# A change to a kernel

A Trainium2 kernel in Tile. Each change is traced through the code before it is run; then its result is given, and at the end why.

## The inputs

From the reference program:

~~~python
D_MODEL = 1024
BATCH = 1
SEQ = 1024
DEPTH = 1
CHUNK = 64
D_MIX = D_MODEL
GLA_W = D_MIX // 2
GLA_HEADS = 4
GLA_DV = GLA_W // GLA_HEADS
GLA_DK = GLA_DV // 2
GLA_QK_W = GLA_HEADS * GLA_DK
GLA_GATE_RANK = 16
GLA_GATE_TAU = 16.0
HGRN_W = D_MIX // 4
HGRN_HEADS = 4
HGRN_DV = HGRN_W // HGRN_HEADS
HGRN_DK = 64
HGRN_QK_W = HGRN_HEADS * HGRN_DK
SB_W = D_MIX - GLA_W - HGRN_W
SB_HEADS = 4
SB_DH = SB_W // SB_HEADS
SB_BLOCK = 128
IN_WIDTHS = (GLA_QK_W, GLA_QK_W, GLA_W, GLA_GATE_RANK, GLA_W,
             HGRN_QK_W, HGRN_QK_W, HGRN_W, HGRN_W,
             SB_W, SB_W, SB_W, SB_W)
D_IN = sum(IN_WIDTHS)
EPS = 1e-6
ATT_HEADS = 8
ATT_KV_HEADS = 2
ATT_HEAD_DIM = 64
ATT_GROUP = ATT_HEADS // ATT_KV_HEADS
WINDOW = 128
BLOCK = 128
ML_HEADS = 4
ML_HEAD_DIM = 128
ML_CHUNK = 64
CONV_WIDTH = 4
MEM_LEN = 256
X_HEADS = 4
X_HEAD_DIM = 128
N_GROUPS = 4
EXPERTS_PER_GROUP = 8
N_EXPERTS = N_GROUPS * EXPERTS_PER_GROUP
TOP_K = 2
D_EXPERT = 512
MOE_BLOCK = 128
def setup_inputs(seed=0):
    out = dict(first_inputs(seed))
    for name, value in second_inputs(seed + 1).items():
        if name != "x":
            out[name + "_2"] = value
    return out
def setup_inputs(seed=0):
    import zlib
    import numpy as np
    out = dict(_drawn_inputs(seed))
    spreads = {}
    factors = {'b_gla_gate': 3.055,
     'conv_b_2': 7.19,
     'norm_att_out_2': 3.36,
     'norm_ml_out_2': 3.345,
     'norm_cross_2': 8.0,
     'norm_mem_2': 8.0,
     'b_router_group_2': 30.904,
     'b_router_expert_2': 40.912,
     'norm_final_2': 7.913,
     'norm_ffn_2': 8.0}
    for name, (base, spread) in spreads.items():
        noise = np.random.default_rng([zlib.crc32(name.encode()), seed]).standard_normal(out[name].shape)
        drawn = base * np.exp(spread * noise) if base else spread * noise
        out[name] = __import__('jax').numpy.asarray(drawn.astype(out[name].dtype))
    for name, factor in factors.items():
        out[name] = (out[name] * factor).astype(out[name].dtype)
    return out
~~~

## The kernel

This version passes the check below. Parts that the changes do not touch are left out, as marked.

~~~python
import math
from contextlib import ExitStack
import concourse.bass as bass
import concourse.tile as tile
from concourse import mybir
from concourse._compat import with_exitstack
from concourse.masks import make_identity
F32 = mybir.dt.float32
F32R = mybir.dt.float32r
I32 = mybir.dt.int32
U8 = mybir.dt.uint8
BF16 = mybir.dt.bfloat16
# ... lines 13 to 17 left out
S = 1024
D = 1024
# ... lines 20 to 29 left out
):
    nc = tc.nc
    pe, act, dve, pool, sp = nc.tensor, nc.scalar, nc.vector, nc.gpsimd, nc.sync
    def A(o, i, f, **kw):
        act.activation(out=o, in_=i, func=f, **kw)
    def TT(o, a, b, op, eng=None):
        (eng or dve).tensor_tensor(out=o, in0=a, in1=b, op=op)
# ... lines 37 to 41 left out
    def STT(o, a, s, b, op0, op1, **kw):
        dve.scalar_tensor_tensor(out=o, in0=a, scalar=s, in1=b, op0=op0, op1=op1, **kw)
    MUL, ADD, SUB, MAX, MIN, POW = (
        ALU.mult, ALU.add, ALU.subtract, ALU.max, ALU.min, ALU.pow)
# ... lines 46 to 67 left out
    def vec_cols(v, n, eng=None):
        a = col(n)
        (eng or sp).dma_start(out=a, in_=v.rearrange("(k p) -> p k", p=128))
# ... lines 71 to 77 left out
    def split(hi, lo, src, scale=None):
# ... lines 79 to 84 left out
    def slab(parts, k, n):
        raw = wp.tile([128, 1024], F32, name="raw", tag="raw", bufs=2)
# ... lines 87 to 92 left out
        p_, s_ = (wp, 2) if len(wps) == 1 or n_w[0] % 3 < 2 else (wps[1], 1)
        n_w[0] += 1
        hi = p_.tile([128, 1024], F32R, name="whi", tag="whi", bufs=s_)
        lo = p_.tile([128, 1024], F32R, name="wlo", tag="wlo", bufs=s_)
# ... lines 97 to 111 left out
    def proj_fm(hT, parts, n=128, k=8):
# ... lines 113 to 117 left out
    def proj_tm(hT, w, c0, done, kk=8, n=256, bk=None):
# ... lines 119 to 122 left out
        def part(j, k0):
            o = os_[j]
            for k in range(k0, k0 + step):
                for a in range(2):
                    ts_ = slice((2 * j + a) * 128, (2 * j + a + 1) * 128)
                    hi, lo = ws[k // step]
# ... lines 129 to 162 left out
        A(r, ms, AF.Ln, bias=epsc[0:o.shape[0]])
        A(r, r, AF.Exp, scale=-0.5)
# ... lines 165 to 169 left out
        A(junk, xt, AF.Square, scale=float(n) ** -0.5, accum_out=ss)
# ... lines 171 to 173 left out
    def feat(srcs, scale=None, bias=None, n=HALF, ks=range(8)):
        out_ = []
        for k in ks:
# ... lines 177 to 179 left out
            hi, lo = fslice(n)
# ... lines 181 to 190 left out
    def mix2_rows(h):
        xr = load_rows(u_d, h)
        for t, xt in enumerate(xr):
# ... lines 194 to 197 left out
    def cross_rows(h):
        xr = load_rows(x2_d, h)
        for t, xt in enumerate(xr):
            TS(xt, xt, rms[:, 1, 4 * h + t:4 * h + t + 1], MUL)
        return xr
    def rows_of(h, t, n=1):
        return slice(h * HALF + t * 128, h * HALF + (t + n) * 128)
    def load_rows(src, h, n=4, tag="xt", bufs=4, p=None, after=None):
        xr = []
        for t in range(n):
            xt = (p or nx).tile([128, D], F32, name=tag, tag=tag, bufs=bufs)
# ... lines 209 to 214 left out
    def resid_out(h, yT, w, kk, src, dst, kind, mul=None, pre=None, wide=None):
        sq = st.tile([128, 4, 4], F32, name="sqs", tag="sqs", bufs=2)
        rest_ = []
        for n in range(4):
            cs_ = slice(n * 256, (n + 1) * 256)
# ... lines 220 to 283 left out
    A(cs, cs, AF.Ln, bias=1.0)
    A(cs, cs, AF.Exp, scale=-1.0)
# ... lines 286 to 290 left out
    G = 2
    wl_raw = wp.tile([128, 1024], F32, name="raw", tag="raw", bufs=2)[:, 0:128].rearrange("p (k n) -> p k n", k=8)
# ... lines 293 to 317 left out
    def ada_gate():
        for n in range(2):
# ... lines 320 to 323 left out
            for k0 in range(0, 8, 2):
                raw = wp.tile([128, 1024], F32, name="raw", tag="raw", bufs=2)
# ... lines 326 to 332 left out
    with ExitStack() as ad_stack:
# ... lines 334 to 336 left out
        for g in range(G):
            was.append([])
            for i in range(8):
                raw = adp.tile([128, 2, 1024 // G], F32, name="wa", tag="wa", bufs=8 * G)
# ... lines 341 to 353 left out
        for k in range(8):
# ... lines 355 to 371 left out
            hi, lo = fslice()
# ... lines 373 to 390 left out
        with tc.high_priority(offset=800):
# ... lines 392 to 396 left out
    def gla_levels(key, h, q, k, sp_, v, dv, cexp, write):
# ... lines 398 to 468 left out
        TT(d.rearrange("p (c t) -> p c t", t=128), P3, P3[:, :, 127:128].to_broadcast([128, 4, 128]), SUB, eng=pool)
        kd = a1.tile([128, HALF], F32, name="kd", tag="kp", bufs=2)
        A(kd, d, AF.Exp, scale=cexp)
        TT(kd, k, kd, MUL)
        qs = a1.tile([128, HALF], F32, name="qs", tag="E", bufs=3)
        A(qs, P, AF.Exp, scale=-cexp)
        TT(qs, q, qs, MUL)
        dec = a1.tile([128, 4], F32, name="dec", tag="dec", bufs=2)
        A(dec, P[:, 127::128], AF.Exp, scale=-cexp)
# ... lines 478 to 481 left out
        A(kt.rearrange("p c d -> p (c d)"), o, AF.Copy)
# ... lines 483 to 487 left out
        before = []
        for ch in range(4):
            s0 = states.get(key)
            before.append(s0)
# ... lines 492 to 497 left out
            else:
                STT(s1, s0, dec[:, ch:ch + 1], up[:, ch, 0:dv], MUL, ADD)
            states[key] = s1
        def last():
            ov = atb2()[:, :, 0:4 * dv].rearrange("p h (c n) -> p h c n", c=4)
            for ch in range(4):
                for hh in range(2):
                    r = slice(64 * hh, 64 * hh + 64)
# ... lines 506 to 512 left out
    def norm_out(y, ov, f0, dv, gated):
        ss = st.tile([128, 8], F32, name="ss8", tag="ss4", bufs=4)
        for hh in range(2):
            sq = st.tile([128, 512], F32, name="sq", tag="ft", bufs=2)
            A(sq[:, 0:4 * dv], ov[:, hh].rearrange("p c n -> p (c n)"), AF.Square, scale=float(dv) ** -0.5)
# ... lines 518 to 524 left out
        for hh in range(2):
            for ch in range(4):
                yv = y[:, ch, f0 + hh * dv:f0 + (hh + 1) * dv]
                STT(yv, ov[:, hh, ch], ss[:, 4 * hh + ch:4 * hh + ch + 1], yv, MUL, MUL)
    def silu(o, src, mul=False):
# ... lines 530 to 534 left out
        else:
            A(o, src, AF.Copy)
        A(ev, ev, AF.Exp)
        A(ev, ev, AF.Ln, bias=1.0)
        A(ev, ev, AF.Exp, scale=-1.0)
# ... lines 540 to 542 left out
    def memory_rows():
        nmm = vec_cols(norm_mem_2[0], 8)
        mr = load_rows(mem_2[0], 0, 2)
        for xt in mr:
            r = rstd_of(xt, D, junk_tile())
            TS(xt, xt, r, MUL)
        for k in range(8):
# ... lines 550 to 553 left out
            mT.append((t[:, 0], t[:, 1]))
    def memory_out(i, t):
        sp.dma_start(out=mem_d[i], in_=t.bitcast(F32))
# ... lines 557 to 567 left out
    def first_mixer(h, hT, ahead):
# ... lines 569 to 572 left out
        def values(c0):
            v = a1.tile([128, 4, 256], F32, name="vv", tag="vv", bufs=2)
            proj_tm(hT, w_in[0], c0, lambda i, b: A(v[:, 2 * i:2 * i + 2], b, AF.Copy))
# ... lines 576 to 594 left out
        A(lrs, lr[0:32], AF.Copy)
        sps = []
        for pr in range(2):
# ... lines 598 to 600 left out
            s_ = a1.tile([128, HALF], F32, name="sp", tag="sp", bufs=2)
# ... lines 602 to 604 left out
            STT(s_, g, nbg[:, pr:pr + 1], e, ADD, MAX)
            sps.append(s_)
        qc = a1.tile([128, 2, HALF], F32, name="qc", tag="qc", bufs=1)
        for j in range(2):
            fm(2576 + 128 * j, lambda b, j=j: A(qc[:, j], b, AF.Copy, scale=0.125))
            fm(2832 + 128 * j, lambda b, j=j: A(kc_full[:, j, h * HALF:(h + 1) * HALF], b, AF.Copy))
        proj_tm(hT, w_in[0], 3088, lambda i, b: A(vc_full[:, 4 * h + 2 * i:4 * h + 2 * i + 2], b, AF.Copy))
        y_sb = ytile()
        for t in range(4):
            with tc.high_priority(offset=0):
# ... lines 615 to 617 left out
                for pr in range(2):
                    carry = [None, None]
                    for s0 in range((n // 4) * 4, -1, -4):
                        ns = min(4, n + 1 - s0)
                        w = ns * 128
                        for hh in range(2):
                            r = slice(64 * hh, 64 * hh + 64)
# ... lines 625 to 629 left out
                            A(z[:, 0:w], zp[:, 0:w], AF.Copy)
                            if s0 + ns - 1 == n:
                                dg = slice(w - 128, w)
# ... lines 633 to 636 left out
                            TT(cu[:, 0:w], z[:, 0:w], e[:, 0:w], SUB, eng=pool)
# ... lines 638 to 646 left out
                            TT(z[:, 0:w], z[:, 0:w], cu[:, 0:w], SUB, eng=pool)
# ... lines 648 to 658 left out
                A(y_sb[:, t], os_[:, 0:256], AF.Copy)
        def qk(c0, c1):
            q = a1.tile([128, HALF], F32, name="q", tag="q", bufs=2)
            k = a1.tile([128, HALF], F32, name="k", tag="k", bufs=2)
            fm(c0, lambda b: A(q, b, AF.Copy, scale=0.125))
            fm(c1, lambda b: A(k, b, AF.Copy))
# ... lines 665 to 679 left out
        def qk_b(pr):
# ... lines 681 to 683 left out
            s_ = a1.tile([128, HALF], F32, name="sp", tag="sp", bufs=2)
            def forget(b):
                e = a1.tile([128, HALF], F32, name="spe", tag="E", bufs=3)
                d = a1.tile([128, HALF], F32, name="spx", tag="d", bufs=2)
                A(k, b, AF.Copy)
                TS(e, b, -1.0, MUL, 40.0, MIN)
                A(e, e, AF.Exp)
                A(d, e, AF.Ln, scale=lb[:, pr:pr + 1], bias=1.0)
                A(e, e, AF.Ln, bias=1.0)
                STT(s_, k, -1.0, e, MUL, MAX)
                STT(k, k, -1.0, s_, MUL, SUB)
# ... lines 695 to 728 left out
    def second_rows():
        xt = load_rows(x[0], 1)
        for x_ in xt:
            r = rstd_of(x_, D, junk_tile())
            TS(x_, x_, r, MUL)
        return xt
    yT = first_mixer(0, hT0, early(second_rows, scale=scc, bias=shc))
    sp.dma_start(out=fnw, in_=final_norm_w.partition_broadcast(128))
    for a_, v_ in ((nmx, norm_mix_2), (ncr, norm_cross_2)):
        sp.dma_start(out=a_, in_=v_[0].rearrange("(k p) -> p k", p=128))
# ... lines 739 to 741 left out
    yT = first_mixer(1, hT, early(lambda: mix2_rows(0), scale=nmx))
# ... lines 743 to 749 left out
    wps.append(mkpool("wp2", wp2_stack))
    x3_d = tc.dram_tile([S, D], F32)
# ... lines 752 to 754 left out
    sp.dma_start(out=nco[:, 0:4], in_=norm_att_out_2[0].rearrange("(k p) -> p k", p=128))
    sp.dma_start(out=nco[:, 4:8], in_=norm_ml_out_2[0].rearrange("(k p) -> p k", p=128))
    cvb = vec_cols(conv_b_2[0], 8)
    cvw = a2.tile([128, 4, 8], F32, name="cvw")
    for j in range(4):
        sp.dma_start(out=cvw[:, j], in_=conv_w_2[0, j].rearrange("(k p) -> p k", p=128))
    bgt = col(1)
    pool.memset(bgt, 0.0)
    sp.dma_start(out=bgt[0:4], in_=b_gates_2[0, 0:4].rearrange("(p o) -> p o", o=1))
    sp.dma_start(out=bgt[32:36], in_=b_gates_2[0, 4:8].rearrange("(p o) -> p o", o=1))
    sinks = col(8)
    sp.dma_start(out=sinks, in_=att_sinks_2[0].partition_broadcast(128))
    wg = a2.tile([128, 8, 64], F32R, name="wg")
    wgl = a2.tile([128, 8, 64], F32R, name="wgl")
    wg_raw = wp.tile([128, 1024], F32, name="raw", tag="raw", bufs=2)[:, 0:512].rearrange("p (k n) -> p k n", k=8)
    pool.memset(wg_raw, 0.0)
    sp.dma_start(out=wg_raw[:, :, 0:4], in_=kview(w_in_2[0])[:, :, 2816:2820])
    sp.dma_start(out=wg_raw[:, :, 32:36], in_=kview(w_in_2[0])[:, :, 2820:2824])
# ... lines 773 to 791 left out
    def first_norm(h):
        def pre(xp, t, cs_):
            for a in range(2):
                STT(xp[:, a], xp[:, a], rms[:, 0, 4 * h + t + a:4 * h + t + a + 1], fnw[:, cs_], MUL, MUL)
        return pre
    pools = {}
    def mt(shape, name, tag, bufs, dt=F32):
        return pools["mix"].tile(shape, dt, name=name, tag=tag, bufs=bufs)
    def mlstm(h, hT, y, yT, ahead):
# ... lines 801 to 813 left out
        A(e, e, AF.Ln, bias=1.0)
# ... lines 815 to 823 left out
        for nm, r_ in (("B", B), ("A", Ar)):
            rowc[nm] = a2.tile([4, 1], F32, name="rc" + nm, tag="rc" + nm, bufs=2)
            pool.tensor_copy(out=rowc[nm], in_=r_[:, HALF - 1:HALF])
# ... lines 827 to 834 left out
        A(ct, o[:, 0:256].rearrange("p (c n) -> p c n", c=4), AF.Copy)
        v = mt([128, 4, 4, 129], "mv", "mv", 1)
        pool.memset(v[:, :, :, 128:129], 1.0)
        for j in range(2):
            proj_tm(hT, w_in_2[0], 1792 + 256 * j,
                    lambda i, b, j=j: [A(v[:, 2 * i + t, 2 * j:2 * j + 2, 0:128], b[:, t].rearrange(
                        "p (h n) -> p h n", h=2), AF.Copy) for t in range(2)])
# ... lines 842 to 847 left out
        def conv(f, dst):
            b = proj_fm(hT, [win[:, :, 768 + 128 * f:768 + 128 * f + 128]])
            raw = mt([128, HALF + 3], "cr", "cr", 2)
            pool.tensor_copy(out=raw[:, 0:3], in_=hist[:, f])
            A(raw[:, 3:], b, AF.Copy)
            pool.tensor_copy(out=hist[:, f], in_=raw[:, HALF:HALF + 3])
            acc = mt([128, HALF], "ca", "ca", 2)
            A(acc, raw[:, 0:HALF], AF.Identity, scale=cvw[:, 0, f:f + 1], bias=cvb[:, f:f + 1])
            for j in range(1, 4):
                STT(acc, raw[:, j:j + HALF], cvw[:, j, f:f + 1], acc, MUL, ADD)
            e_ = mt([128, HALF], "ce", "ce", 1)
            TS(e_, acc, -1.0, MUL, 40.0, MIN, eng=pool)
            A(e_, e_, AF.Exp)
            A(e_, e_, AF.Ln, bias=1.0)
            A(e_, e_, AF.Exp, scale=-1.0)
            TT(dst, acc, e_, MUL, eng=pool)
        def step_a(hd, q, k):
# ... lines 865 to 871 left out
            for ch in range(4):
                cs_ = slice(ch * 128, (ch + 1) * 128)
                A(dt[:, ch], bc[:, cs_], AF.Exp, scale=-1.0, bias=acol[:, ch:ch + 1])
                A(qf[:, cs_], bc[:, cs_], AF.Exp, scale=-1.0, bias=aend[:, hd, ch:ch + 1])
# ... lines 876 to 883 left out
            for ch in range(4):
                cs_ = slice(ch * 128, (ch + 1) * 128)
                pe.matmul(out=sc[:, cs_], lhsT=k[:, cs_], rhs=q[:, cs_], start=True, stop=True)
            p_ = mt([128, 4, 128], "mp", "mp", 2)
            TT(p_, sc.rearrange("p (c t) -> p c t", c=4), dt, MUL)
# ... lines 889 to 892 left out
            return p_, kt, qf, wk
        def step_b(hd, p_, kt, qf, wk):
# ... lines 895 to 899 left out
            for ch in range(4):
                u = up[ch // 2][:, (ch % 2) * 129:(ch % 2) * 129 + 129]
                s0 = ml_state[hd]
                before.append(s0)
# ... lines 904 to 906 left out
                else:
                    STT(s1, s0, wk[:, 4 + ch:5 + ch], u, MUL, ADD)
                ml_state[hd] = s1
            for a in range(2):
                ov = bank("ml", 2)
                for ch in (2 * a, 2 * a + 1):
                    cs_ = slice(ch * 128, (ch + 1) * 128)
                    o = ov[:, (ch % 2) * 129:(ch % 2) * 129 + 129]
                    s0 = before[ch]
                    pe.matmul(out=o, lhsT=p_[:, ch], rhs=v[:, ch, hd], start=True, stop=s0 is None)
                    if s0 is not None:
                        pe.matmul(out=o, lhsT=qf[:, cs_], rhs=s0, start=False, stop=True)
# ... lines 919 to 927 left out
        def ogate(i, b, j):
# ... lines 929 to 932 left out
            A(e_, e_, AF.Exp, scale=-1.0)
            yv = y[:, 2 * i:2 * i + 2, 512 + 256 * j:768 + 256 * j]
            TT(yv, yv, e_, MUL)
        def step_d(hd):
            hs = slice(512 + hd * 128, 512 + hd * 128 + 128)
            sq = st.tile([128, 4, 128], F32, name="sq", tag="ft", bufs=2)
            A(sq, y[:, :, hs], AF.Square, scale=float(128) ** -0.5)
# ... lines 940 to 962 left out
    def window(h, hT, y, yT):
        win = kview(w_in_2[0])
        hs = slice(h * HALF, (h + 1) * HALF)
        q = mt([128, 4, HALF], "wq", "wq", 1)
        for j in range(4):
            A(q[:, j], proj_fm(hT, [win[:, :, 64 * j:64 * j + 64], win[:, :, 256 + 64 * j:256 + 64 * j + 64]]),
              AF.Copy, scale=0.125)
        A(k_full[:, hs], proj_fm(hT, [win[:, :, 512:640]]), AF.Copy)
        vt = mt([128, HALF], "vt", "ca", 2)
        A(vt, proj_fm(hT, [win[:, :, 640:768]]), AF.Copy)
# ... lines 973 to 975 left out
        for t in range(4):
# ... lines 977 to 980 left out
            lg = mt([128, 8, 256], "lg", "lg", 1)
            mx = mt([128, 8], "mx", "mx", 2)
            for j in range(0, 4, 2):
                sc = [bank("sc", 2) for _ in range(2)]
                for g in range(2):
                    for jj in range(2):
                        r = slice(64 * g, 64 * g + 64)
                        pe.matmul(out=sc[g][:, jj * 256:jj * 256 + w], lhsT=q[r, j + jj, t * 128:(t + 1) * 128],
                                  rhs=k_full[r, k0:k0 + w], start=True, stop=True)
                for g in range(2):
                    for jj in range(2):
                        hd = g * 4 + j + jj
                        STT(lg[:, hd, 0:w], ndist[:, first:256], 2.0 ** -(hd + 1), sc[g][:, jj * 256:jj * 256 + w],
                            MUL, ADD)
            dve.reduce_max(out=mx, in_=lg[:, :, 0:w], axis=AX.X)
# ... lines 996 to 1001 left out
            for hd in range(8):
                A(lg[:, hd, 0:w], lg[:, hd, 0:w], AF.Exp, bias=mx[:, hd:hd + 1], accum_out=sm[:, hd:hd + 1])
# ... lines 1004 to 1007 left out
            for hd in range(0, 8, 2):
                tp = tpb()
                transpose4(tp, [lg[:, hd + i // nk, (i % nk) * 128:(i % nk) * 128 + 128] for i in range(2 * nk)])
# ... lines 1011 to 1032 left out
    def memory():
        for i, shape in enumerate(([128, 4, 256], [128, 2, 512])):
            for j, nm in enumerate("hl"):
                t = xp_.tile(shape, F32R, name="kv"[i] + nm)
                mem_kv["kv"[i] + nm] = t
                for p in range(2):
                    v = t[:, 2 * p:2 * p + 2] if i == 0 else t[:, :, 256 * p:256 * p + 256]
                    sp.dma_start(out=v.bitcast(F32), in_=mem_d[2 * i + p, :, j])
    def cross_q(hT, hds=range(4)):
        qT = []
        wv = kview(w_cq_2[0])
        for hd in hds:
            b = proj_fm(hT, [wv[:, :, hd * 128:(hd + 1) * 128]])
            t = xp_.tile([128, 2, HALF], F32R, name="cq", tag="cq", bufs=8)
            qT.append((t[:, 0], t[:, 1]))
            split(*qT[-1], b, KS)
        return qT
    def cross_att(h, qT, between=lambda hd: None):
        kTh, kTl, cvh, cvl = (mem_kv[n_] for n_ in ("kh", "kl", "vh", "vl"))
        oT = []
        for hd in range(4):
            pt = xp_.tile([128, 2, 2, HALF], F32R, name="pth", tag="pth", bufs=2)
            for tt in range(2):
                scv = bank("sc", 2).rearrange("p (b n) -> p b n", b=2)
                for i in range(2):
                    ts_ = slice((2 * tt + i) * 128, (2 * tt + i + 1) * 128)
# ... lines 1059 to 1063 left out
                p_ = xp_.tile([128, 2, 256], F32, name="cp", tag="cp", bufs=2)
                for i in range(2):
                    A(p_[:, i], scv[:, i], AF.Exp, bias=mx[:, i:i + 1], accum_out=sm[:, i:i + 1])
                dve.reciprocal(out=sm, in_=sm)
                TT(p_, p_, sm[:, :, None].to_broadcast([128, 2, 256]), MUL, eng=dve)
                tp = tpb()
                transpose4(tp, [p_[:, i % 2, (i // 2) * 128:(i // 2) * 128 + 128] for i in range(4)])
                ts_ = slice(tt * 256, (tt + 1) * 256)
# ... lines 1072 to 1074 left out
            for s_ in range(2):
                v_ = slice(hd * 128, (hd + 1) * 128)
                mm3(o, (cvh[:, s_, v_], cvl[:, s_, v_]), (pt[:, 0, s_], pt[:, 1, s_]), s_ == 0, s_ == 1)
            t_ = xp_.tile([128, 2, HALF], F32R, name="cq", tag="cq", bufs=8) if h == 0 else \
                nx.tile([128, 2, HALF], F32R, name="co", tag="xt", bufs=4)
            oT.append((t_[:, 0], t_[:, 1]))
            split(*oT[-1], o)
        return oT
    def cross_out(h, oT):
        wr, brow = wr_["w"]
        nff = wr_["n"]
        xr = load_rows(x2_d, h, tag="xr", bufs=8, p=cr, after=xr_after[h] if h == 0 else None)
        sq = st.tile([128, 4, 4], F32, name="sqs", tag="sqs", bufs=2)
        lg = bank("ml", 2)
        pend = []
        for n in range(4):
            cs_ = slice(n * 256, (n + 1) * 256)
            def add(j, b, n=n, cs_=cs_):
                for t in range(2):
                    TT(xr[2 * j + t][:, cs_], b[:, t], xr[2 * j + t][:, cs_], ADD)
                for t in range(2):
                    A(junk_tile()[:, 0:256], xr[2 * j + t][:, cs_], AF.Square, scale=float(D) ** -0.5,
# ... lines 1097 to 1109 stand in the diff
                              start=(n == 0 and j == 0 and i == 0), stop=(n == 3 and j == 1 and i == 3))
            if h == 0:
                proj_tm(oT, w_co_2[0], n * 256, add, kk=4)
            else:
                proj_tm(oT, w_co_2[0], n * 256, add, kk=4, bk=(mmb, lambda: bank("sc", 2))[n % 2])()
        pend.pop()()
# ... lines 1116 to 1126 stand in the diff
    y_d = tc.dram_tile([2 * S, D], F32)
    wr_ = {}
    def router_weights():
        wr = cr.tile([128, 8, 36], F32, name="wr")
        sp.dma_start(out=wr[:, :, 0:4], in_=kview(w_router_group_2[0]))
        sp.dma_start(out=wr[:, :, 4:36], in_=kview(w_router_expert_2[0]))
        brow = cr.tile([128, 36], F32, name="brow")
        sp.dma_start(out=brow[:, 0:4], in_=b_router_group_2[0].partition_broadcast(128))
        sp.dma_start(out=brow[:, 4:36], in_=b_router_expert_2[0].partition_broadcast(128))
        nffc = cr.tile([128, 8], F32, name="nffc")
        sp.dma_start(out=nffc, in_=norm_ffn_2[0].rearrange("(k p) -> p k", p=128))
        TT(wr, wr, nffc[:, :, None].to_broadcast([128, 8, 36]), MUL)
        wr_["w"] = (wr, brow)
        nff = nx.tile([128, D], F32, name="nff", tag="fnw")
        sp.dma_start(out=nff, in_=norm_ffn_2[0].partition_broadcast(128))
        wr_["n"] = nff
    mix_stack = ExitStack()
    pools["mix"] = mkpool("mix", mix_stack)
    for h in range(2):
        y = mt([128, 4, D], "y2", "y2", 1)
        yT = [None] * 8
        window(h, hT, y, yT)
        mlstm(h, hT, y, yT, early(lambda: mix2_rows(1), scale=nmx) if h == 0 else
              early(lambda: cross_rows(0), scale=ncr))
# ... lines 1151 to 1163 left out
    o0 = cross_att(0, q0, lambda hd: q1.extend(cross_q(hT, [hd])))
# ... lines 1165 to 1172 left out
    NE, C = 32, 128
    er2 = mkpool("er2")
    mo2 = mkpool("mo2")
    rr = mo2.tile([128, 16, 2 * NE], F32R, name="rr")
    rt = mkpool("rt")
    mo = mkpool("mo")
    idt = mo.tile([128, NE, 2], I32, name="idt")
    posk = mo.tile([128, 16], F32, name="posk")
    pk = mo.tile([128, 2, 8], F32, name="pk")
# ... lines 1182 to 1185 left out
    ew = mkpool("ew")
    er = mkpool("er")
    def route():
# ... lines 1189 to 1192 left out
        on = tl([128, 128], "on", F32R)
# ... lines 1194 to 1206 left out
        eb = tl([128, NE], "eb")
        pool.iota(eb, pattern=[[1024, NE]], base=0, channel_multiplier=0, allow_small_or_imprecise_dtypes=True)
# ... lines 1209 to 1221 left out
        g, e = lgt[:, :, 0:4], lgt[:, :, 4:36].rearrange("p t (g j) -> p t g j", g=4)
# ... lines 1223 to 1228 left out
        STT(ein, o1, -1e30, ein, MUL, ADD)
        m2, o2 = first_max(ein, 8, "2")
        oh = []
        for i, o_ in enumerate((o1, o2)):
            t_ = tl([128, 8, 4, 8], f"oh{i}")
            TT(t_, goh[:, :, :, None].to_broadcast([128, 8, 4, 8]), o_[:, :, None, :].to_broadcast([128, 8, 4, 8]), MUL)
            oh.append(t_.rearrange("p t g j -> p t (g j)"))
            rv = rr[:, i * 8:i * 8 + 8].rearrange("p t (e k) -> p t e k", k=2)
            for kk, src in enumerate((rows_[:, 0], rows_[:, 1 + i])):
                TT(rv[:, :, :, kk], oh[i], src[:, :, None].to_broadcast([128, 8, NE]), MUL, eng=pool)
        both = tl([128, 8, NE], "both", F32R)
# ... lines 1240 to 1243 left out
        for s_ in range(1, 8):
            pe.matmul(out=pp[:, s_ * NE:256], lhsT=on, rhs=both[:, 0:8 - s_].rearrange("p t e -> p (t e)"),
                      start=False, stop=(s_ == 7))
        pin = [tl([128, 8, NE], f"pin{i}") for i in range(2)]
# ... lines 1248 to 1260 left out
        r1 = tl([128, 8], "r1")
        TS(r1, d, 1.0, ADD)
        dve.reciprocal(out=r1, in_=r1)
        TT(pk[:, 0], r1, gw, MUL)
        TT(pk[:, 1], pk[:, 0], d, MUL)
        cnt = tl([128, NE], "cnt", F32R)
        dve.reduce_sum(out=cnt.bitcast(F32), in_=both.bitcast(F32).rearrange("p t e -> p e t"), axis=AX.X)
        pc = bank("gu", 4)
# ... lines 1269 to 1274 stand in the diff
        for i in range(2):
            TT(pin[i], oh[i], eb[:, None, :].to_broadcast([128, 8, NE]), MUL)
            dve.reduce_sum(out=posk[:, i * 8:i * 8 + 8], in_=pin[i], axis=AX.X)
        TT(posk, posk, pos0, ADD)
    pos0 = mo.tile([128, 16], F32, name="pos0")
    twos = mo.tile([128, 1], F32, name="twos")
    pool.memset(twos, 2.0 * S)
    def table(pos, rhs, n, out_i):
        o = bank("gu", 4)
        for i in range(2):
            m = ew.tile([128, 8, 128], F32R, name="mt_", tag="ys", bufs=2)
            TT(m, islot[:, None].to_broadcast([128, 8, 128]),
               pos[:, 8 * i:8 * i + 8, None].to_broadcast([128, 8, 128]), ALU.is_equal)
            for j in range(8):
                pe.matmul(out=o[:, 0:n], lhsT=m[:, j], rhs=rhs(8 * i + j), start=(i + j == 0), stop=(i + j == 8))
# ... lines 1290 to 1305 stand in the diff
        TT(lo[:, 0:n], raw[:, 0:n], hi[:, 0:n].bitcast(F32), SUB)
        return hi, lo
    def gather(xe, itok):
        pool.indirect_dma_start(out=xe, out_offset=None, in_=xn_d[:, :],
                                in_offset=bass.IndirectOffsetOnAxis(ap=itok, axis=0),
                                bounds_check=S - 1, oob_is_err=False)
    def x_tile():
        return [mo2.tile([128, 8, 128], F32R, name=n_, tag=n_, bufs=2) for n_ in ("xh", "xl")]
# ... lines 1314 to 1317 left out
    def up_half(o, xs, w, half, mid=None):
        for i in range(4):
            k = 4 * half + i
            mm3(o, (xs[0][:, k], xs[1][:, k]), [p_[:, i * 512:(i + 1) * 512] for p_ in w], k == 0, k == 7)
# ... lines 1322 to 1329 left out
    def down_half(yo, hs, w, half):
        for i in range(2):
            k = 2 * half + i
            for n in range(2):
                c0 = i * 1024 + n * 512
                mm3(yo[:, n], (hs[0][:, k], hs[1][:, k]), [p_[:, c0:c0 + 512] for p_ in w], k == 0, k == 3)
    def scatter(yo, irow):
        ys = ew.tile([128, D], F32, name="ys", tag="ys", bufs=2)
        A(ys, yo.rearrange("p a n -> p (a n)"), AF.Copy)
        put(ys, irow)
    def put(ys, irow):
        pool.indirect_dma_start(out=y_d[:, :], out_offset=bass.IndirectOffsetOnAxis(ap=irow, axis=0),
                                in_=ys, in_offset=None, bounds_check=2 * S - 1, oob_is_err=False)
    units = []
    for e in range(NE + 1):
        new = [(nm, e, half) for nm in "gu" for half in range(2)] if e < NE else []
        old = [("d", e - 1, half) for half in range(2)] if e else []
        units += new[0:1] + old + new[1:] if e == NE - 1 else new + old
    ring_of, at, last_in, n_in = [], [], {}, {}
    for i in range(len(units)):
        nm = wide[i % len(wide)] if i < WIDE else "eraw"
        slot = (nm, n_in.get(nm, 0) % rings[nm][1])
        n_in[nm] = n_in.get(nm, 0) + 1
        ring_of.append(nm)
        at.append(last_in.get(slot, -1))
        last_in[slot] = i
    w_src = {"g": w_e_gate_2, "u": w_e_up_2, "d": w_e_down_2}
    raws = {}
    def load_unit(i):
        nm, e, half = units[i]
        raws[i] = eload(w_src[nm][e, half], ring_of[i])
    for i in range(len(wide)):
        if ring_of[i] == "eraw2":
            load_unit(i)
    route_ = route()
    next(route_)
    xes = [ew.tile([128, D], F32, name=f"xe{i}") for i in range(2)]
    for t_ in xes:
        pool.memset(t_, 0.0)
    with tc.high_priority(offset=200):
        table(pos0, lambda j: rr[:, j], 2 * NE, idt.rearrange("p e k -> p (e k)"))
    next(route_, None)
# ... lines 1372 to 1382 stand in the diff
    TS(d_, posk.rearrange("p (i t) -> p i t", i=2), -1024.0 * (NE - 1), ADD)
    g_ = mo.tile([128, 2, 8], F32, name="g_")
    TS(g_, d_, 0.0, ALU.is_ge)
    TT(g_, g_, pk, MUL)
    TT(g_[:, 0], g_[:, 0], g_[:, 1], ADD)
    TT(d_[:, 0], d_[:, 0], d_[:, 1], MAX)
    lm = ew.tile([128, 8, 128], F32, name="lm", tag="ys", bufs=2)
    TT(lm, islot[:, None].to_broadcast([128, 8, 128]), d_[:, 0, :, None].to_broadcast([128, 8, 128]), ALU.is_equal)
    for g in range(2):
        tp = bank("tpe", 2)
        transpose4(tp, [lm[:, 4 * g + i] for i in range(4)])
        A(onehot[:, 4 * g:4 * g + 4], tp.rearrange("p (k n) -> p k n", k=4), AF.Copy)
    o = bank("gu", 4)
    for t in range(8):
# ... lines 1397 to 1408 stand in the diff
        rounds = nc.values_load(rounds_t[0:1, 0:1], min_val=0, max_val=7)
    with tc.For_i(0, rounds) as r_:
        with tc.For_i(0, NE) as e_:
            pos = ew.tile([128, 16], F32, name="pos", tag="pos", bufs=1)
            TS(pos, posk, shift, SUB)
            ti = ew.tile([128, 2], I32, name="ti", tag="ti", bufs=1)
            table(pos, lambda j: tkr[:, j], 2, ti)
            lx = ew.tile([128, D], F32, name="lx", tag="ys", bufs=2)
            pool.memset(lx, 0.0)
            gather(lx, ti[:, 0:1])
# ... lines 1419 to 1422 left out
            for w in (w_e_gate_2, w_e_up_2):
                o = bank("gu", 4)
                for half in range(2):
                    up_half(o, xs, lsplit(w[bass.ds(e_, 1), half].rearrange("o p n -> (o p) n")), half)
                gu.append(o)
            hb = ew.tile([128, 512], F32, name="hb", tag="hb", bufs=2)
            A(hb, gu[0], AF.Silu)
            TT(hb, hb, gu[1], MUL)
            tp = bank("tpe", 2)
            h_part(tp, hb)
            hs = h_tile()
            split(*hs, tp.rearrange("p (k n) -> p k n", k=4))
            yo = y_bank()
            for half in range(2):
                down_half(yo, hs, lsplit(w_e_down_2[bass.ds(e_, 1), half].rearrange("o p n -> (o p) n")), half)
            scatter(yo, ti[:, 1:2])
# ... lines 1439 to 1455 stand in the diff
        TT(dg, ident[:, None].to_broadcast([128, 8, 128]), pk[:, 1, :, None].to_broadcast([128, 8, 128]), MUL, eng=pool)
# ... lines 1457 to 1472 stand in the diff
        for n in range(2):
            cs_ = slice(n * 512, n * 512 + 512)
            o = bank("gu", 4)
            pe.matmul(out=o, lhsT=dg[:, t], rhs=yt[:, D + n * 512:D + n * 512 + 512], start=True, stop=False)
            for i, p_ in enumerate(ys):
                pe.matmul(out=o, lhsT=onehot[:, t], rhs=p_[:, cs_], start=False, stop=(i == 1 and t not in ON_PE))
            if t in ON_PE:
# ... lines 1480 to 1487 stand in the diff
            A(xt, xt, AF.Copy, scale=r)
            TT(xt, xt, nfw_[0], MUL, eng=pool)
        else:
            STT(xt, xt, r, nfw_[0], MUL, MUL)
        sp.dma_start(out=out[0, t * 128:(t + 1) * 128, :], in_=xt)
    with tc.manual_schedule():
        xss[0] = x_tile()
# ... lines 1495 to 1501 stand in the diff
                split_unit(i + AHEAD)
            w = parts.pop(i)
            if nm in "gu":
                if half == 0:
                    banks[nm, e] = bank("gu", 4)
                if (nm, half) == ("g", 0) and e:
                    def mid():
                        tps[e - 1] = bank("tpe", 2)
                        h_part(tps[e - 1], hbs.pop(e - 1))
                else:
                    mid = None
                up_half(banks[nm, e], xss[e], w, half, mid)
                if (nm, half) == ("g", 0) and e:
                    hss[e - 1] = h_tile()
                    split(*hss[e - 1], tps.pop(e - 1).rearrange("p (k n) -> p k n", k=4))
                if (nm, half) == ("g", 1):
                    hbs[e] = ew.tile([128, 512], F32, name="hb", tag="hb", bufs=2)
                    A(hbs[e], banks.pop(("g", e)), AF.Silu)
                if nm == "u":
                    if half:
                        TT(hbs[e], hbs[e], banks.pop(("u", e)), MUL)
                    if e + 1 < NE:
                        if half == 0:
                            xss[e + 1] = x_tile()
                        x_part(xes[(e + 1) % 2], xss[e + 1], half)
                        if half and e + 3 < NE:
                            gather(xes[(e + 1) % 2], idt[:, e + 3, 0:1])
            else:
                if e == NE - 1 and half == 0:
                    tp = bank("tpe", 2)
                    h_part(tp, hbs.pop(e))
                    hss[e] = h_tile()
                    split(*hss[e], tp.rearrange("p (k n) -> p k n", k=4))
                if half == 0:
                    yos[e] = y_bank()
                down_half(yos[e], hss[e], w, half)
# ... lines 1538 to 1549 stand in the diff
           pk[:, 0, ON_PE[0]:ON_PE[-1] + 1, None].to_broadcast([128, len(ON_PE), 128]), MUL, eng=pool)
# ... lines 1551 to 1556 stand in the diff
                if t_ < 2:
                    first_sum(3 + t_)
            rsq(ssf[:, t:t + 2], ssf[:, t:t + 2], 2)
            if t:
                last_norm(t - 2)
                last_norm(t - 1)
        last_norm(6)
        last_norm(7)
_INS = ['x', 'c', 'w_ada', 'b_ada', 'w_in', 'w_gla_gate2', 'b_gla_gate', 'gla_norm_w', 'hgrn_lb_logits',
# ... lines 1566 to 1570 left out
def kernel(**inputs):
# ... lines 1572 to 1578 left out
    for name in _INS:
# ... lines 1580 to 1585 left out
        args.append(nc.dram_tensor(f"in_{name}_dram", a.shape, _mybir.dt.from_np(a.dtype), kind="ExternalInput").ap())
    for i, (shape, dtype) in enumerate(_OUTS):
        dt = _mybir.dt.from_np(_np.dtype(dtype))
        args.append(nc.dram_tensor(f"out_{i}_dram", shape, dt, kind="ExternalOutput").ap())
# ... lines 1590 to 1593 left out
~~~

## The check

Each version is built for the chip and then run in the instruction-level simulator with its race detector on. The run must end, and the outputs must be finite and agree with the reference within bounds. A version can fail by a data race, a semaphore race, a deadlock, NaN or inf, wrong values, a read of memory that it has not written, or a refusal by the build. The simulator fills memory that was never written with NaN and refuses most reads of bytes that still belong to an earlier tile. Tile gives a tile its slot at its first write; tiles of one tag take their slots in the order in which the code first writes them, while other ready work may be reordered; a deadlock over slots is found when the kernel is built.

## Change 1, to the kernel above

~~~diff
--- before.py
+++ after.py
@@ -1097,13 +1097,19 @@
                       accum_out=sq[:, 2 * j + t, n:n + 1])
                 if pend:
                     pend.pop()()
-                pend.append(lambda: logits(j, n))
-            def logits(j, n):
+                pend.append(lambda: logits(j, n, cs_))
+            def logits(j, n, cs_):
                 tp = tpb() if h == 0 else bank("sc", 2)
                 transpose4(tp, [xr[2 * j + i // 2][:, (2 * n + i % 2) * 128:(2 * n + i % 2 + 1) * 128]
                                 for i in range(4)])
                 xT = nx.tile([128, 512], F32, name="xT", tag="xp", bufs=XPB)
                 A(xT, tp, AF.Copy)
+                if n > 1:
+                    c_ = slice(0, 768) if n == 2 else cs_
+                    for t in range(2 * j, 2 * j + 2):
+                        act.dma_start(out=x3_d[rows_of(h, t), c_], in_=xr[t][:, c_])
+                    for t in range(2 * j, 2 * j + 2):
+                        TT(xr[t][:, c_], xr[t][:, c_], nff[:, c_], MUL, eng=pool)
                 for i in range(4):
                     t = 2 * j + i // 2
                     pe.matmul(out=lg[:, t * 36:t * 36 + 36], lhsT=xT[:, i * 128:(i + 1) * 128], rhs=wr[:, 2 * n + i % 2],
@@ -1116,11 +1122,11 @@
         r = st.tile([128, 4], F32, name="ssr", tag="ss4", bufs=4)
         dve.reduce_sum(out=r, in_=sq, axis=AX.X)
         rsq(r, r, 4)
-        for t in range(4):
-            STT(lgt[:, 4 * h + t], lg[:, t * 36:t * 36 + 36], r[:, t:t + 1], brow, MUL, ADD)
+        with tc.high_priority():
+            for t in range(4):
+                STT(lgt[:, 4 * h + t], lg[:, t * 36:t * 36 + 36], r[:, t:t + 1], brow, MUL, ADD)
         for t, xt in enumerate(xr):
-            act.dma_start(out=x3_d[rows_of(h, t), :], in_=xt)
-            STT(xt, xt, r[:, t:t + 1], nff, MUL, MUL)
+            A(xt, xt, AF.Copy, scale=r[:, t:t + 1])
             act.dma_start(out=xn_d[rows_of(h, t), :], in_=xt)
     lgt = const.tile([128, 8, 36], F32, name="lgt")
     xn_d = tc.dram_tile([S, D], F32)
@@ -1269,6 +1275,7 @@
         pe.matmul(out=pc[:, 0:NE], lhsT=on.bitcast(F32), rhs=cnt.bitcast(F32), start=True, stop=True)
         mc = tl([128, 1], "mc")
         dve.reduce_max(out=mc, in_=pc[:, 0:NE], axis=AX.X)
+        STT(mc, idt[:, 0, 0:1], 0.0, mc, MUL, ADD)
         TS(mc, mc, -1.0, ADD)
         dve.tensor_copy(out=rounds_t, in_=mc)
         TS(rounds_t, rounds_t, 7, ALU.arith_shift_right)
@@ -1290,16 +1297,17 @@
         A(out_i, o[:, 0:n], AF.Identity, scale=-1.0, bias=twos)
     RAWB, RAWB2 = 6, 5
     HB = 3
-    WIDE = 150
+    WIDE = 187
     rings = {"eraw": (er, RAWB), "eraw2": (er2, RAWB2)}
     wide = ["eraw"] * RAWB + ["eraw2"] * RAWB2
     def eload(src, nm="eraw"):
         raw = rings[nm][0].tile([128, 2048], F32, name=nm, tag=nm, bufs=rings[nm][1])
         sp.dma_start(out=raw, in_=src)
         return raw
-    def esplit(raw, n=2048):
-        hi = ew.tile([128, 2048], F32R, name="ehi", tag="ehi", bufs=HB)
-        lo = ew.tile([128, 2048], F32R, name="elo", tag="elo", bufs=HB)
+    def part_tile(nm, i, dt=F32R):
+        return ew.tile([128, 2048], dt, name=nm, tag=f"{nm}{i % HB}", bufs=1)
+    def esplit(raw, i, n=2048):
+        hi, lo = part_tile("ehi", i), part_tile("elo", i)
         A(hi, raw, AF.Copy)
         if n < 2048:
             TT(lo[:, n:], raw[:, n:], hi[:, n:].bitcast(F32), SUB, eng=pool)
@@ -1372,11 +1380,9 @@
     for i in range(len(wide)):
         if i not in raws:
             load_unit(i)
-    for e in range(2):
-        gather(xes[e], idt[:, e, 0:1])
-    zt = ew.tile([128, D], F32, name="zt", tag="ys", bufs=2)
-    pool.memset(zt, 0.0)
-    put(zt, idt[:, NE - 1, 1:2])
+    with tc.high_priority(offset=200):
+        for e in range(2):
+            gather(xes[e], idt[:, e, 0:1])
     onehot = mo.tile([128, 8, 128], F32R, name="onehot")
     last_w = mo.tile([128, 1], F32, name="last_w")
     d_ = mo.tile([128, 2, 8], F32, name="d_")
@@ -1397,12 +1403,13 @@
         pe.matmul(out=o[:, 0:1], lhsT=lm[:, t], rhs=g_[:, 0, t:t + 1], start=(t == 0), stop=(t == 7))
     dve.tensor_copy(out=last_w, in_=o[:, 0:1])
     def lsplit(src):
-        raw = ew.tile([128, 2048], F32, name="lraw", tag="elo", bufs=HB)
+        raw = part_tile("ehi", 2, F32)
         sp.dma_start(out=raw, in_=src)
-        hi = ew.tile([128, 2048], F32R, name="lhi", tag="ehi", bufs=HB)
-        lo = ew.tile([128, 2048], F32R, name="llo", tag="elo", bufs=HB)
+        hi, lo = part_tile("ehi", 1), part_tile("elo", 1)
         split(hi, lo, raw)
         return hi, lo
+    parts, raws0 = {}, raws.pop(0)
+    parts[0] = esplit(raws0, 0)
     shift = mo.tile([128, 1], F32, name="shift")
     pool.memset(shift, float(C))
     with tc.tile_critical():
@@ -1439,17 +1446,18 @@
             TS(shift, shift, 1024.0, ADD)
         TS(shift, shift, float(C - NE * 1024), ADD)
     AHEAD = HB - 1
-    parts, banks, hbs, hss, tps, xss, yos = {}, {}, {}, {}, {}, {}, {}
+    banks, hbs, hss, tps, xss, yos = {}, {}, {}, {}, {}, {}
     def split_unit(i):
         nm, e, half = units[i]
-        parts[i] = esplit(raws.pop(i), 1024 if (nm, half) in (("u", 1), ("d", 1)) else 2048)
+        parts[i] = esplit(raws.pop(i), i, 1024 if (nm, half) in (("u", 1), ("d", 1)) else 2048)
     x3t, yts, nfw_ = [], [], []
-    def rest_of_stream():
-        for i in range(4):
-            xt = er2.tile([128, 2048], F32, name="x3t", tag="eraw2", bufs=RAWB2)
-            sp.dma_start(out=xt.rearrange("p (a n) -> p a n", a=2),
-                         in_=x3_d[i * 256:(i + 1) * 256, :].rearrange("(a p) n -> p a n", p=128))
-            x3t.extend((xt[:, 0:D], xt[:, D:]))
+    ZERO_AT = 5
+    def rest_of_stream(i):
+        xt = er2.tile([128, 2048], F32, name="x3t", tag="eraw2", bufs=RAWB2)
+        sp.dma_start(out=xt.rearrange("p (a n) -> p a n", a=2),
+                     in_=x3_d[i * 256:(i + 1) * 256, :].rearrange("(a p) n -> p a n", p=128))
+        x3t.extend((xt[:, 0:D], xt[:, D:]))
+    def norm_and_weights():
         t = er2.tile([128, 2048], F32, name="nfw", tag="eraw2", bufs=RAWB2)
         sp.dma_start(out=t[:, 0:D], in_=norm_final_2.partition_broadcast(128))
         dg = t[:, D:].rearrange("p (t n) -> p t n", t=8)
@@ -1457,16 +1465,17 @@
         nfw_.extend((t[:, 0:D], dg))
     def row_of_y():
         t = len(yts)
-        yt = er.tile([128, 2 * D], F32, name="fy", tag="eraw", bufs=RAWB)
+        yt = er.tile([128, 2 * D], F32, name="fy", tag="eraw", bufs=RAWB) if t < RAWB else \
+            part_tile("e" + ("hi", "lo")[t - RAWB], len(units) - 3, F32)
         sp.dma_start(out=yt, in_=y_d.rearrange("(t k) d -> t (k d)", k=2)[t * 128:(t + 1) * 128, :])
         yts.append(yt)
     def rows_of_y():
         for _ in range(RAWB):
             row_of_y()
     ssf = mo.tile([128, 8], F32, name="ssf")
-    ON_PE = (5, 6, 7)
+    ON_PE, ON_POOL = (7,), (5, 6)
     def first_sum(t):
-        if t not in ON_PE:
+        if t not in ON_PE + ON_POOL:
             STT(x3t[t], yts[t][:, 0:D], pk[:, 0, t:t + 1], x3t[t], MUL, ADD)
     def last_sum(t, ys):
         xt, yt, dg = x3t[t], yts[t], nfw_[1]
@@ -1480,8 +1489,6 @@
                 pe.matmul(out=o, lhsT=dg0[:, ON_PE.index(t)], rhs=yt[:, cs_], start=False, stop=True)
             TT(xt[:, cs_], xt[:, cs_], o, ADD)
         A(junk_tile(), xt, AF.Square, scale=float(D) ** -0.5, accum_out=ssf[:, t:t + 1])
-        if len(yts) < 8:
-            row_of_y()
     def last_norm(t):
         xt, r = x3t[t], ssf[:, t:t + 1]
         if t in (1, 3):
@@ -1495,7 +1502,7 @@
         x_part(xes[0], xss[0], 0)
         x_part(xes[0], xss[0], 1)
         gather(xes[0], idt[:, 2, 0:1])
-        for i in range(AHEAD):
+        for i in range(1, AHEAD):
             split_unit(i)
         for i, (nm, e, half) in enumerate(units):
             if i + AHEAD < len(units):
@@ -1538,12 +1545,21 @@
                 if half and e < NE - 1:
                     scatter(yos.pop(e), idt[:, e, 1:2])
                     if e == NE - 2:
-                        rest_of_stream()
                         rows_of_y()
             for k in range(len(units)):
                 if at[k] == i:
                     load_unit(k)
-        ys = [ew.tile([128, 2048], F32R, name="e" + p_, tag="e" + p_, bufs=HB)[:, 0:D] for p_ in ("hi", "lo")]
+            if i - len(units) + 12 in range(4):
+                rest_of_stream(i - len(units) + 12)
+            if i == len(units) - 8:
+                norm_and_weights()
+            if (nm, e, half) == ("u", ZERO_AT, 0):
+                zt = ew.tile([128, D], F32, name="zt", tag="ys", bufs=2)
+                pool.memset(zt, 0.0)
+                put(zt, idt[:, NE - 1, 1:2])
+        row_of_y()
+        row_of_y()
+        ys = [part_tile("e" + p_, len(units) - 2)[:, 0:D] for p_ in ("hi", "lo")]
         yo = yos.pop(NE - 1).rearrange("p a n -> p (a n)")
         dg0 = ew.tile([128, len(ON_PE), 128], F32, name="dg0", tag="hb", bufs=2)
         TT(dg0, ident[:, None].to_broadcast([128, len(ON_PE), 128]),
@@ -1551,6 +1567,9 @@
         for t in range(3):
             first_sum(t)
         split(*ys, yo, last_w)
+        for t in ON_POOL:
+            A(yts[t][:, 0:D], yts[t][:, 0:D], AF.Copy, scale=pk[:, 0, t:t + 1])
+            TT(x3t[t], x3t[t], yts[t][:, 0:D], ADD, eng=pool)
         for t in range(0, 8, 2):
             for t_ in (t, t + 1):
                 last_sum(t_, ys)
~~~

### Trace

1. Hunks, in order.
- `cross_out`/`logits`: `cs_` is passed in. For n of 2 and 3, `x3_d` is stored by columns and `xr` is multiplied in place by `nff` on Pool. The tail becomes an ACT copy scaled by `r`, and the `lgt` STTs get high priority.
- `route`: a DVE STT reads `idt[:, 0, 0:1]` (int32) into `mc`.
- Rings: `WIDE` goes from 150 to 187. Tags `ehi`/`elo` with 3 bufs become `ehi0..2`/`elo0..2` with 1 buf each.
- Prologue: the gathers get priority, `zt` moves, `lsplit` uses fixed slots, and unit 0 is split before the overflow loop.
- Stream tail: x3t loads at set iterations, `fy` 6 and 7 in part tiles, `ON_PE` is (7,), `ON_POOL` is (5, 6).

2. Is `xr` scaled before all its readers are done? `add` runs the previous `pend` entry and then appends its own, so the order is add(0,0), add(1,0)+logits(0,0), …, add(1,2)+logits(0,2), add(0,3)+logits(1,2), add(1,3)+logits(0,3), then logits(1,3).
At logits(0,2), rows 0 and 1 already have their sums and Squares for n=0..2. Transposes for n=0 and 1 were written earlier, and the n=2 transpose precedes the `if n > 1`. `slice(0, 768)` covers exactly columns of n=0,1,2. add(0,3) touches only 768:1024, and logits(0,3) stores and scales those after their Square and transpose. Each column is stored raw once and multiplied once.
The in-place multiply must follow the DMA that reads the tile; Tile tracks that WAR on `xr[t]`. The late-bound `logits` name is harmless, because j, n and `cs_` are all arguments.

3. Value of the tail: old x·r·nff, new (x·nff)·r. Pool's operands are all SBUF, so the PSUM ban is not met. ACT with a [128,1] scale pointer is the form `A(xt, xt, AF.Copy, scale=r)` also takes. The router already has `nffc` folded into `wr`, and it reads the unscaled transposes. High priority changes ordering among ready work only; `lg` and `r` are still dependencies.

4. Is `idt` written before the STT reads it? `table(pos0, …)` writes it between `next(route_)` and `next(route_, None)`. The `yield` is not printed, but from `r1 = tl(...)` to the end of `route` every line is printed and none yields, so the first stop is earlier and `mc` belongs to the second part. The read follows the write.
`idt` holds twos − o converted to int32, which is finite, so 0·idt + mc = mc. The Trainium skill says integer operands of VectorE are converted to fp32, and mixed input types raise no stated objection. All operands are [128,1] in SBUF.

5. Ring arithmetic. Units: 4 + 31·6 + 2 = 192. 187 = 17·11, giving 102 `eraw` and 85 `eraw2` units below 187, then 187..191 in `eraw`. The last `eraw2` units are 182..186. The last `eraw` holders are unit 181 in slot 5 and 187..191 in slots 0..4; those five load at iterations 176..180.
x3t tiles come at i = 180..183 and take the slots of 182..185. `split_unit(i + AHEAD)` has split exactly 182..185 by then. `norm_and_weights` at 184 takes the slot of 186, split at the top of 184. Each slot has its last reader already written, so SP and Pool wait only on earlier work. No later `eraw2` load exists.

6. `rows_of_y` runs at i = 186 (184 is g31 half 0, 185 and 186 are d30). `fy` 0 takes slot 5 (unit 181, done), `fy` 1 and 2 follow 187 and 188 (split by 186), `fy` 3..5 follow 189..191, split at 187..189, later in the text. Can SP block for ever? Its remaining weight loads ended at 180, and splits of 189..191 run on ACT, DVE and Pool out of raws already loaded by earlier SP DMAs. Nothing in iterations 187..191 needs SP, so the waits are met. With the old 150, units 186..191 held the six slots and 189..191 were equally unsplit, so the count agrees with code the builder accepted, in addition to the chain just listed.

7. Part slots. Unit i uses i % 3, and splitting i+2 at iteration i reuses the slot of i−1, whose matmuls were written at i−1. Trip 0: unit 0 was split early, `range(1, AHEAD)` splits 1, iteration 0 splits 2, iteration 1 splits 3 into slot 0 after unit 0's matmuls. Middle, i=100: 102 → slot 0, held by 99. Last: 191 → slot 2 at 189, held by 188.
After the loop `fy` 6 and 7 use 189 % 3 = 0 (`ehi0`, `elo0`), consumed at 189; `ys` uses 190 % 3 = 1, consumed at 190. Bytes: 6 × 8 KiB before and after.

8. Does the overflow loop overwrite unit 0's parts? `lsplit` takes `ehi2` for raw, `ehi1` and `elo1`; slot 0 is untouched. With one buffer each, the second `lsplit` waits for the first half's matmuls, already written by `up_half` or `down_half`. `raws.pop(0)` follows the loads, and unit 11 reloads that slot at iteration 0. Unit 0 is ("g",0,0), so the default n=2048 is right.

9. `zt` at ("u",5,0), i = 30: tag `ys` has 2 bufs, the holders being scatters 2 and 3; it takes the slot of scatter 2, whose DMA completes by itself. The zeroed rows are expert 31's first 128 slots. No scatter inside the stream writes those rows (e < NE − 1), and overflow rounds write slots past 128. All `fy` reads come at 186 or later and depend on `y_d`, so the zeros are there first, and Tile's completion waits cover what queue order does not.

10. Final sums: `first_sum` covers 0..2 and 3..4; 5 and 6 are scaled by ACT in place on columns 0:D and added by Pool; 7 goes through `dg0`. `last_sum` reads only columns D: for 5 and 6, untouched by the scaling. For t=5,6 `stop` now falls on i=1, and 7 still stops in its own branch. `yts` has 6 + 2 = 8 entries before use. The removed `row_of_y` call in `last_sum` is replaced by the two after the loop.

11. Weighing: no step leaves a fault. The riskiest new access is the x3t and norm tiles entering `eraw2` at 180..184, with no iteration to spare; `split_unit(i + AHEAD)` at the top of the same iteration closes it. Residual doubt lies in the builder's view of the int32 STT input and in slot waits under the fixed order. The forecast is that the version passes.

Verdict before the run: it passes the check (chance of passing: 82 in 100).

### Result

The version passed the check. It also gave the right result on a Trainium2 chip.

## Why change 1 passed

A near version deadlocked:

~~~text
DeadlockException: Deadlock detected!
Tile eraw_15355 (needed by I-15356, InstDMACopy from kernel.py::1305) is waiting for a slot of tag 'eraw' (without tag= or offset=, a tile's tag is its name) of pool 'er' (bufs=6); all of that tag's slots are held by eraw_15020, eraw_15022, eraw_15024, eraw_15026, eraw_15028, eraw_15334.
Tile lraw_15162 (needed by I-15091, BassTileLoopBlock from kernel.py::1417) is waiting for a slot of tag 'elo' of pool 'ew' (bufs=3); only 1 of that tag's slots is held (by elo_15070), but this control-flow block can't start until as many are free as its body uses.
[cut]
~~~

From that version to this one (the hunks that bear on the fault; 3 others are left out):

~~~diff
--- before.py
+++ after.py
@@ -1305,7 +1305,8 @@
         sp.dma_start(out=raw, in_=src)
         return raw
-    def esplit(raw, n=2048):
-        hi = ew.tile([128, 2048], F32R, name="ehi", tag="ehi", bufs=HB)
-        lo = ew.tile([128, 2048], F32R, name="elo", tag="elo", bufs=HB)
+    def part_tile(nm, i, dt=F32R):
+        return ew.tile([128, 2048], dt, name=nm, tag=f"{nm}{i % HB}", bufs=1)
+    def esplit(raw, i, n=2048):
+        hi, lo = part_tile("ehi", i), part_tile("elo", i)
         A(hi, raw, AF.Copy)
         if n < 2048:
@@ -1403,12 +1404,11 @@
     dve.tensor_copy(out=last_w, in_=o[:, 0:1])
     def lsplit(src):
-        raw = ew.tile([128, 2048], F32, name="lraw", tag="elo", bufs=HB)
+        raw = part_tile("ehi", 2, F32)
         sp.dma_start(out=raw, in_=src)
-        hi = ew.tile([128, 2048], F32R, name="lhi", tag="ehi", bufs=HB)
-        lo = ew.tile([128, 2048], F32R, name="llo", tag="elo", bufs=HB)
+        hi, lo = part_tile("ehi", 1), part_tile("elo", 1)
         split(hi, lo, raw)
         return hi, lo
     parts, raws0 = {}, raws.pop(0)
-    parts[0] = esplit(raws0)
+    parts[0] = esplit(raws0, 0)
     shift = mo.tile([128, 1], F32, name="shift")
     pool.memset(shift, float(C))
~~~

The easiest place to break is unit 0's early split, `parts[0] = esplit(raws0, 0)`, written before the overflow loops. `up_half` reads its two tiles only in the stream after those loops, so they stay held across the loop block.

The line that keeps this right is `tag=f"{nm}{i % HB}", bufs=1` in `part_tile`. Unit 0 sits alone in `ehi0` and `elo0`, while `lsplit` takes `ehi2`, `ehi1` and `elo1`, which nothing holds when the block starts.

In the near version all parts shared `ehi` and `elo` with `bufs=HB`, 3. The message names the loop block, `BassTileLoopBlock`, waiting for `lraw_15162` of tag `elo`, with one of three slots held by `elo_15070`, likely unit 0's low part. `lraw` and `llo` rotate through that tag in the body. Two free slots were too few, so the body's use counts as three. The part is freed only after the loop, which cannot start before it is freed.

The rule, from the message, is that a control-flow block starts only when as many of a tag's slots are free as the tiles first written in its body use. The waiting `eraw_15355` is likely a later stream load held up behind this. The near build gave no program; this version also gave the right result on the chip.

The trace in hindsight. The forecast was right. Step 8 decided it: `slot 0 is untouched` names the tag split that keeps the loop clear of unit 0's parts. It asked about overwriting and waits inside the loop, and did not ask whether the loop block could start while a part was held. The recount gives 192 units, 102 `eraw` and 85 `eraw2` below 187, x3t loads at 180 to 183, `zt` at 30, and last part slots 0 and 1, as written. Step 4 placed the unprinted yield by inference, and step 2 took the order of j from `proj_tm`, partly left out. The result settles step 11's doubts: the int32 input of the STT was accepted, and the slot waits were met.

To carry over. When a tile is written before a Tile loop and read after it, check whether its tag is also used in the loop body, since the block starts only with as many slots free as that body uses. Separate tags for the held tile and the body's tiles closed it here.
